# A change to a kernel

A Trainium2 kernel in Tile. Each change is traced through the code before it is run; then its result is given, and at the end why.

## The inputs

From the reference program:

~~~python
D_MODEL = 1024
BATCH = 1
SEQ = 512
DEPTH = 2
N_A_LAYERS = DEPTH // 2
N_B_LAYERS = DEPTH - N_A_LAYERS
N_HEADS = 16
HEAD_DIM = 64
N_KV_GROUPS = 4
HEADS_PER_GROUP = N_HEADS // N_KV_GROUPS
D_FF = 4 * D_MODEL
CONV_WIDTH = 3
CMP_BLOCK = 32
CMP_STRIDE = 16
SEL_BLOCK = 64
SEL_TOP_N = 16
WINDOW = 512
PHI_HIDDEN = 256
N_BUCKETS = 32
MAX_DISTANCE = 128
Q_BLOCK = 128
EPS = 1e-6
NEG_INF = -1e30
FORCED_SCORE = 1e9
kernel_name = "yoco_shortconv_nsa_hybrid"
_drawn_inputs = setup_inputs
def setup_inputs(seed: int = 0) -> dict:
    key = jax.random.key(seed)
    ks = jax.random.split(key, 22)
    f32 = jnp.float32
    D, H, G, dh = D_MODEL, N_HEADS, N_KV_GROUPS, HEAD_DIM
    def nrm(k, shape, scale):
        return jax.random.normal(k, shape, f32) * scale
    return {
        "x": nrm(ks[0], (BATCH, SEQ, D), 1.0),
        "rel_bias": nrm(ks[1], (N_BUCKETS, H), 0.5),
        "norm_mix": 1.0 + nrm(ks[2], (DEPTH, D), 0.1),
        "norm_mlp": 1.0 + nrm(ks[3], (DEPTH, D), 0.1),
        "mlp_w1": nrm(ks[4], (DEPTH, D, D_FF), D ** -0.5),
        "mlp_w2": nrm(ks[5], (DEPTH, D_FF, D), 0.5 * D_FF ** -0.5),
        "a_w_in": nrm(ks[6], (N_A_LAYERS, D, 3 * D), D ** -0.5),
        "a_conv_w": nrm(ks[7], (N_A_LAYERS, CONV_WIDTH, D), CONV_WIDTH ** -0.5),
        "a_w_out": nrm(ks[8], (N_A_LAYERS, D, D), D ** -0.5),
        "kv_norm": 1.0 + nrm(ks[9], (D,), 0.1),
        "w_kv": nrm(ks[10], (D, 6 * G * dh), D ** -0.5),
        "cmp_pe_k": nrm(ks[11], (CMP_BLOCK, dh), 0.1),
        "cmp_pe_v": nrm(ks[12], (CMP_BLOCK, dh), 0.1),
        "phi_k_w1": nrm(ks[13], (CMP_BLOCK * dh, PHI_HIDDEN), (CMP_BLOCK * dh) ** -0.5),
        "phi_k_w2": nrm(ks[14], (PHI_HIDDEN, dh), PHI_HIDDEN ** -0.5),
        "phi_v_w1": nrm(ks[15], (CMP_BLOCK * dh, PHI_HIDDEN), (CMP_BLOCK * dh) ** -0.5),
        "phi_v_w2": nrm(ks[16], (PHI_HIDDEN, dh), PHI_HIDDEN ** -0.5),
        "b_w_qg": nrm(ks[17], (N_B_LAYERS, D, H * dh + 3 * H), D ** -0.5),
        "b_w_o": nrm(ks[18], (N_B_LAYERS, H * dh, D), (H * dh) ** -0.5),
        "final_norm": 1.0 + nrm(ks[19], (D,), 0.1),
    }
def setup_inputs(seed=0):
    import zlib
    import numpy as np
    out = dict(_drawn_inputs(seed))
    spreads = {}
    factors = {'kv_norm': 3.348, 'cmp_pe_k': 8.0, 'cmp_pe_v': 3.63}
    for name, (base, spread) in spreads.items():
        noise = np.random.default_rng([zlib.crc32(name.encode()), seed]).standard_normal(out[name].shape)
        drawn = base * np.exp(spread * noise) if base else spread * noise
        out[name] = __import__('jax').numpy.asarray(drawn.astype(out[name].dtype))
    for name, factor in factors.items():
        out[name] = (out[name] * factor).astype(out[name].dtype)
    return out
~~~

## The kernel

This version passes the check below. Parts that the changes do not touch are left out, as marked.

~~~python
import math
from contextlib import ExitStack
import numpy as np
import concourse.bass as bass
import concourse.tile as tile
from concourse import mybir
from concourse._compat import with_exitstack
F32 = mybir.dt.float32
F16 = mybir.dt.float16
AF = mybir.ActivationFunctionType
OP = mybir.AluOpType
PSUM = bass.MemoryType.PSUM
DRAM = bass.MemoryType.DRAM
S, D, F, H, G, DH = 512, 1024, 4096, 16, 4, 64
EPS = 1e-6
SW = 256.0
# ... lines 17 to 19 left out
SR = 16.0
SQ = 64.0
SK = 4.0
SP = 1024.0
SV = 16.0
SO = 16.0
SL = SQ * SK
# ... lines 27 to 37 left out
def body(ctx, tc, x, rel_bias, norm_mix, norm_mlp, mlp_w1, mlp_w2, a_w_in, a_conv_w, a_w_out,
         kv_norm, w_kv, cmp_pe_k, cmp_pe_v, phi_k_w1, phi_k_w2, phi_v_w1, phi_v_w2,
         b_w_qg, b_w_o, final_norm, ident_c, onehot_c, out):
    nc = tc.nc
    PE, ACT, DVE, POOL = nc.tensor, nc.scalar, nc.vector, nc.gpsimd
# ... lines 43 to 46 left out
    psum = ctx.enter_context(pool("psum", space=PSUM))
    dram = ctx.enter_context(pool("dram", space=DRAM))
    turn = [0]
    def bank(tag, shape=(128, 512)):
        n = {"a": 2, "b": 2, "c": 2, "d": 1, "e": 1}[tag]
        return psum.tile(list(shape), F32, name=tag, bufs=n)
    def acc():
        turn[0] += 1
        return bank("aabbcc"[turn[0] % 6])
    pieces = []
    def cols(w, c0, n, scale, k0=0, kn=8):
        pieces.append((w[k0 * 128:(k0 + kn) * 128, c0:c0 + n].rearrange("(c p) n -> p c n", p=128),
                       (kn, n), scale))
    def up_pair(w, m):
        v = w.rearrange("(c p) (j m n) -> p c j m n", p=128, j=2, n=128)
        for k in (0, 4):
            pieces.append((v[:, k:k + 4, :, m, :], (4, 256), SW))
    def down_blocks(w, p, half):
        v = w.rearrange("(j c p) n -> c p j n", j=2, p=128)
        for c in range(8 * half, 8 * half + 8, 2):
            pieces.append(([v[c + k, :, :, p * 256:(p + 1) * 256] for k in range(2)], None, SW2))
# ... lines 68 to 73 left out
    def block(w, c0, scale=SW, k0=0, kn=8):
        for k in range(k0, k0 + kn, 4):
            cols(w, c0, 256, scale, k, 4)
    v = a_w_in[0].rearrange("(c p) (s n) -> c p s n", p=128, s=3)
    for c in range(8):
        pieces.append((v[c, :, :, 0:256], (3, 256), SW))
    for p in range(1, 4):
        for part in (1, 2, 0):
            block(a_w_in[0], part * D + p * 256)
# ... lines 83 to 100 stand in the diff
            cols(b_w_o[0], p * 256, 256, SW, 2 * g, 4)
    mlp_pieces(1)
    NS, NW, AHEAD, PIECE = 3, 4, 2, 1024
    NS2, NW2, AHEAD2, PIECE2 = 3, 4, 3, 2048
    W_SUMS = ((OP.add, 4, 0, 2), (OP.subtract, 5, 4, 1), (OP.subtract, 6, 1, 0), (OP.subtract, 7, 3, 5))
    R_SUMS = ((OP.subtract, 4, 0, 1), (OP.subtract, 5, 2, 4), (OP.subtract, 6, 2, 0), (OP.subtract, 7, 3, 5))
    PRODUCTS = ((1, 1), (3, 3), (5, 5), (6, 6), (4, 4), (7, 2), (2, 7))
    staged, ready = {}, {}
    pos = {"dma": 0, "cv": 0, "use": 0}
    def blocked(i):
        return pieces[i][1] is None
    def load_piece():
# ... lines 113 to 115 left out
        src, shape, _ = pieces[i]
        if shape is None:
            t = wk[0].tile([128, PIECE2], F32, name="wst2", bufs=NS2)
            for k, u in enumerate(src):
                nc.sync.dma_start(t[:, k * PIECE:k * PIECE + 512].rearrange("p (j n) -> p j n", j=2), u)
        else:
            t = wpool.tile([128, PIECE], F32, name="wst", bufs=NS)
            a, n = shape
            v = t[:, :a * n].rearrange("p (a n) -> p a n", a=a)
            if len(src.shape) == 4:
                v = v.rearrange("p a (j n) -> p a j n", j=2)
                for j in range(2):
                    nc.sync.dma_start(v[:, :, j], src[:, :, j])
            else:
                nc.sync.dma_start(v, src)
        staged[i] = t
        pos["dma"] += 1
    def convert_piece(step=1024):
# ... lines 134 to 136 left out
        _, shape, sc = pieces[i]
        t = staged.pop(i)
        pos["cv"] += 1
        if shape is None:
# ... lines 141 to 143 left out
            hi, lo = (wk[0].tile([128, 2, 7, 128], F16, name=n, bufs=NW2) for n in ("whi2", "wlo2"))
# ... lines 145 to 148 left out
        else:
            a, n = shape
            hi = wpool.tile([128, PIECE], F16, name="whi", bufs=NW)
            lo = wpool.tile([128, PIECE], F16, name="wlo", bufs=NW)
# ... lines 153 to 168 left out
        while i not in ready:
# ... lines 170 to 176 left out
        for _ in gen:
# ... lines 178 to 180 left out
    ones = const.tile([128, 1], F32, name="ones")
    DVE.memset(ones, 1.0)
    zero = const.tile([128, 1], F32, name="zero")
# ... lines 184 to 189 left out
        for _ in range(n):
# ... lines 191 to 194 left out
    ident = const.tile([128, 128], F32, name="ident")
# ... lines 196 to 205 left out
    def load_x(c0, c1):
        hs = slice(c0 * 128, c1 * 128)
# ... lines 208 to 222 left out
    X = const.tile([128, 8, S], F32, name="X")
    vec = const.tile([128, 64], F32, name="vec")
    pv = bank("e")
# ... lines 226 to 229 left out
    def new_split(p, name, bufs=1):
        return tuple(p.tile([128, 8, S], F16, name=name + e, bufs=bufs) for e in "hl")
# ... lines 232 to 239 left out
        ACT.activation(r, ss, AF.Sqrt, bias=eps, scale=1.0 / D)
# ... lines 241 to 244 left out
        DVE.tensor_tensor(t, r, r, op=OP.mult)
        DVE.tensor_tensor(t, t, a, op=OP.mult)
        DVE.scalar_tensor_tensor(r, t, 1.5, r, op0=OP.add, op1=OP.mult)
# ... lines 248 to 255 left out
        ACT.activation(t, p, AF.Copy, scale=scale)
        return t
    class SumSq:
        def __init__(self):
            self.acc = work.tile([128, S], F32, name="ssacc", bufs=1)
            self.n = 0
        def add(self, src):
            if self.n == 0:
                ACT.activation(self.acc, src, AF.Square)
            else:
                q = work.tile([128, S], F32, name="sq", bufs=1)
                ACT.activation(q, src, AF.Square)
                DVE.tensor_tensor(self.acc, self.acc, q, op=OP.add)
            self.n += 1
# ... lines 270 to 275 left out
        PE.matmul(ps, w[0], xs[0], start=start, stop=False)
        PE.matmul(ps, w[0], xs[1], start=False, stop=False)
        PE.matmul(ps, w[1], xs[0], start=False, stop=stop)
    def pair(xs, ps, kn=8, mid=None):
# ... lines 280 to 289 left out
    def ftile(name, bufs=2, n=S):
        return wk[0].tile([128, n], F32, name=name, bufs=bufs)
    def split_to(hi, lo, src, scale=1.0):
        ACT.activation(hi, src, AF.Copy, scale=scale)
        if scale == 1.0:
            DVE.tensor_tensor(lo, src, hi, op=OP.subtract)
        else:
            DVE.scalar_tensor_tensor(lo, src, scale, hi, op0=OP.mult, op1=OP.subtract)
    xs = new_split(wk[0], "x0")
    def x_chunk(c):
        p = bank("de"[c % 2])
        for t in range(4):
            last = PE.transpose(p[:, t * 128:(t + 1) * 128], xt[t][:, c * 128:(c + 1) * 128], ident)
# ... lines 303 to 315 left out
    for p in range(4):
        pc, pu, pb = [], [], []
        if p == 0:
            for dst in (pc, pu, pb):
                dst += [acc(), acc()]
            def first_pairs(dst, w, c):
                part = 1 if dst is pc else 2 if dst is pu else 0
# ... lines 323 to 355 left out
        for dst in (pc, pu, pb):
# ... lines 357 to 392 left out
    for p in range(4):
        po = [acc(), acc()]
# ... lines 395 to 404 left out
    def mlp_up(xs, ss, rh, half, rb):
        turn[0] = 1
        for p in range(8):
            ph = [acc(), acc()]
# ... lines 409 to 424 left out
    def combine(p, acc7, done):
        sc = 1.0 / (SR * SW2)
# ... lines 427 to 429 left out
        both = X[:, 2 * p:2 * p + 2, n2]
# ... lines 431 to 433 left out
        ACT.activation(p1, P1, AF.Copy, scale=sc)
# ... lines 435 to 444 left out
        E.tensor_tensor(both, both, wv, op=OP.add)
# ... lines 446 to 450 left out
    def mlp_down(rh, done, mid=None, last=None):
# ... lines 452 to 484 left out
    def first_half(hp, xs, ss):
        rh = tuple(hp.tile([128, 8, 7, 256], F16, name=n) for n in ("rh", "rl"))
# ... lines 487 to 491 left out
    with pool("hidden_a") as hp:
# ... lines 493 to 496 left out
        def done_a(p):
            for m in range(2):
                ss.add(X[:, 2 * p + m])
            for m in range(2):
                yield
                split_gain(xkv, 2 * p + m, X[:, 2 * p + m], "kv")
        mlp_down(rh, done_a)
    with pool("attn") as ap:
        wk[0] = ap
        xq = new_split(ap, "xq")
        for c in range(8):
            split_gain(xq, c, X[:, c], "mix1")
        KD = ap.tile([128, 2, 2, G, S], F16, name="KD")
        VT = ap.tile([128, 4, 2, 512], F16, name="VT")
        GT = ap.tile([128, 4, 48], F32, name="GT")
        KC = ap.tile([128, 2, G, 32], F16, name="KC")
        VC = ap.tile([128, 2, G, 4, 64], F16, name="VC")
        Qs = {}
        TG, TC = {}, {}
# ... lines 516 to 518 left out
        hmask = const.tile([128, 4], F32, name="hmask")
        DVE.memset(hmask, 0.0)
        for h in range(4):
            DVE.memset(hmask[32 * h:32 * h + 32, h:h + 1], SV / (SR * SW))
        ot = None
        def load_T(g):
            t = ap.tile([128, 4, TW], F32, name="T", bufs=2)
# ... lines 526 to 534 stand in the diff
            nonlocal rbk, rbq, rtok
            r = ss.r
            pr = broadcast_rows(r)
            rbk = row_tile(pr, SK / (SW * SX))
            rbq = row_tile(pr, SQ / 8.0 / (SW * SX))
            rtok = ap.tile([128, 2, 4], F32, name="rtok")
            DVE.tensor_scalar(rtok[:, 0], r, SV / (SW * SX), None, op0=OP.mult)
            DVE.tensor_scalar(rtok[:, 1], r, 1.0 / (SW * SX), None, op0=OP.mult)
        def scaled(ps, rb):
            t = ftile("at_s", 3)
# ... lines 545 to 550 stand in the diff
            po = [abank(), abank()]
            for half in range(2):
                w = next_piece()
                cv = ahead_fine()
                for c in range(4):
                    if mid and (half, c) == (1, 1):
                        mid()
                    for m in range(2):
                        k = 4 * half + c
# ... lines 560 to 566 stand in the diff
            while pos["cv"] < min(pos["use"] + AHEAD, len(pieces)):
                yield from convert_piece(512)
        def keys(br):
            po = yield from gated_pair(xkv, ss.rstd if rbk is None else None)
            if rbk is None:
                rows_after_first()
            for m in range(2):
                t = scaled(po[m], rbk)
                for s in range(2):
                    g, r = 2 * m + s, slice(64 * s, 64 * s + 64)
                    o = slice(64 - 64 * s, 128 - 64 * s)
                    ACT.activation(KD[r, br, 0, g], t[r], AF.Copy)
                    ACT.activation(KD[o, br, 0, g], t[r], AF.Copy)
                    DVE.tensor_tensor(KD[r, br, 1, g], t[r], KD[r, br, 0, g], op=OP.subtract)
                    DVE.tensor_tensor(KD[o, br, 1, g], t[r], KD[r, br, 0, g], op=OP.subtract)
                yield
        def values(br):
            ws = [next_piece(), next_piece()]
            cv = ahead_fine()
            b0, b1 = abank(), abank()
            ps = [b0[:, 0:256], b0[:, 256:512], b1[:, 0:256], b1[:, 256:512]]
            for t in range(4):
                for c in range(8):
                    lx = [u[:, c, t * 128:(t + 1) * 128] for u in xkv]
                    w = ws[c // 4]
                    PE.matmul(ps[t], lx[0], w[0][:, c % 4], start=c == 0, stop=False)
# ... lines 593 to 599 stand in the diff
                lo = VT[:, t, 1, br * 256:br * 256 + 256]
                ACT.activation(hi, ps[t], AF.Copy, scale=rtok[:, 0, t:t + 1])
                DVE.scalar_tensor_tensor(lo, ps[t], rtok[:, 0, t:t + 1], hi, op0=OP.mult, op1=OP.subtract)
            yield
        def gates():
            w = next_piece()
            pg = abank()
            for t in range(4):
                for c in range(8):
                    lx = [u[:, c, t * 128:(t + 1) * 128] for u in xq]
                    o = pg[:, t * 48:(t + 1) * 48]
                    PE.matmul(o, lx[0], w[0][:, c], start=c == 0, stop=False)
                    PE.matmul(o, lx[0], w[1][:, c], start=False, stop=False)
                    PE.matmul(o, lx[1], w[0][:, c], start=False, stop=c == 7)
                yield
            for t in range(4):
                ACT.activation(GT[:, t], pg[:, t * 48:(t + 1) * 48], AF.Sigmoid, bias=zero, scale=rtok[:, 1, t:t + 1])
            DVE.tensor_scalar(GT, GT, SO / (SP * SV), None, op0=OP.mult)
            gc = GT[:, 0].rearrange("p (h b) -> p h b", b=3)[:, :, 0]
            DVE.tensor_scalar(gc, gc, any_, None, op0=OP.mult)
# ... lines 620 to 626 stand in the diff
                    h, r = 2 * m + s, slice(64 * s, 64 * s + 64)
                    o = slice(64 - 64 * s, 128 - 64 * s)
                    ACT.activation(q[r, h], t[r], AF.Copy)
                    POOL.tensor_tensor(q[o, h], t[r], q[r, h], op=OP.subtract)
                yield
            Qs[g] = q
        def raw(which):
            po = yield from gated_pair(xkv)
            kr = ap.tile([128, 2, 8, S], F16, name="big", bufs=1)
            DVE.memset(kr[:, :, 4], 0.0)
            DVE.memset(kr[64:128, :, 0:4, S - 1:S], 0.0)
            for half in range(2):
                at = slice(half, S, 64)
                split_to(kr[:, 0, 4, at], kr[:, 1, 4, at], pet[:, which, 8 * half:8 * half + 8], SK)
            for m in range(2):
                t = ftile("at_s", 3)
# ... lines 643 to 649 stand in the diff
                    nc.sync.dma_start(kr[0:64, :, g, :], hl[r])
                    nc.sync.dma_start(kr[64:128, :, g, 0:S - 32], hl[r, :, 32:S])
                    nc.sync.dma_start(kr[64:128, :, g, S - 32:S - 1], hl[r, :, 1:32])
                yield
            KRs[which] = kr
        KRs = {}
        def phi(which):
            kr = KRs[which]
            ph = [bank("a"), bank("a")]
            for quarter in range(4):
                w = next_piece()
                cv = ahead_fine()
                for c in range(4):
                    cc = 4 * quarter + c
                    at = 64 * (cc % 8) + cc // 8
                    rhs = [kr[:, hl, 0:5, at:at + 31] for hl in range(2)]
                    for m in range(2):
# ... lines 667 to 688 stand in the diff
                        DVE.tensor_copy(w2[i][:, :, d], w[i])
                for m in range(2):
                    mm3(pk[:, 0:128], [u[:, m].rearrange("p a b -> p (a b)") for u in w2],
                        [hs[:, m, i].rearrange("p g j -> p (g j)") for i in range(2)], m == 0, m == 1)
# ... lines 693 to 700 stand in the diff
                for g in range(4):
                    o = pv[:, g * 64:(g + 1) * 64]
                    for m in range(2):
                        lh = [hd[:, m, i, g].rearrange("p h n -> p (h n)") for i in range(2)]
                        PE.matmul(o, lh[0], w[0][:, m], start=m == 0, stop=False)
# ... lines 706 to 712 stand in the diff
                yield
            drain(ahead())
        done = set()
        oT = {}
        ss2 = SumSq()
        xm = None
        def out_proj(g):
            for p in range(4):
                w = next_piece()
                cv = ahead_fine()
                po = [abank(), abank()]
                for c in range(4):
                    for m in range(2):
# ... lines 726 to 732 stand in the diff
                        ss2.add(X[:, 2 * p + m])
                if g == 2:
                    for m in range(2):
                        split_gain(xm, 2 * p + m, X[:, 2 * p + m], "mlp1")
                drain(cv)
# ... lines 738 to 945 stand in the diff
        lead_in[0] = True
        xm = new_split(work, "xs")
        drain(out_proj(2))
    xs = xm
    ss = ss2
    with pool("hidden_b") as hp:
# ... lines 952 to 955 left out
        fng = [work.tile([128, S], F32, name="rb", bufs=3) for _ in range(2)]
        for half in range(2):
            nc.gpsimd.dma_start(fng[half], bass.AP(tensor=final_norm.tensor, offset=final_norm.offset + half * S,
                                                   ap=[[0, 128], [1, S]]))
# ... lines 960 to 963 left out
        def square(v, t, k):
            junk = hp.tile([128, 2, S], F32, name="ml_t", bufs=1)[:, 0, 0:v.shape[1]]
            ACT.activation(junk, v, AF.Square, accum_out=ssf[:, t, k:k + 1])
        def turn_tokens(ps, t, tiles):
            for m, ch in enumerate(tiles):
                PE.transpose(ps[:, m * 128:(m + 1) * 128], X[:, ch, t * 128:(t + 1) * 128], ident)
        def token_major(p, h, tag):
            ps = bank(tag)
            for i in range(2):
                turn_tokens(ps[:, i * 256:(i + 1) * 256], 2 * h + i, (2 * p, 2 * p + 1))
            for i in range(2):
# ... lines 975 to 977 left out
                ACT.activation(o, v, AF.Copy)
                POOL.tensor_tensor(o, o, gains(p), op=OP.mult)
# ... lines 980 to 983 left out
        def done_b(p):
            yield
# ... lines 986 to 1001 left out
        def last_b(acc7, product):
            sc = 1.0 / (SR * SW2)
# ... lines 1004 to 1010 left out
            both = X[:, 6:8, n2]
# ... lines 1012 to 1051 left out
def kernel(**inputs):
# ... lines 1053 to 1059 left out
    for name in _INS + list(consts):
        a = np.ascontiguousarray(consts[name] if name in consts else inputs[name])
        key = name + "_dram"
        arrays[key] = a
        args.append(nc.dram_tensor(key, a.shape, _mybir.dt.from_np(a.dtype), kind="ExternalInput").ap())
    for i, (shape, dt) in enumerate(_OUTS):
        args.append(nc.dram_tensor(f"out_{i}_dram", shape, getattr(_mybir.dt, dt), kind="ExternalOutput").ap())
# ... lines 1067 to 1070 left out
~~~

## The check

Each version is built for the chip and then run in the instruction-level simulator with its race detector on. The run must end, and the outputs must be finite and agree with the reference within bounds. A version can fail by a data race, a semaphore race, a deadlock, NaN or inf, wrong values, a read of memory that it has not written, or a refusal by the build. The simulator fills memory that was never written with NaN and refuses most reads of bytes that still belong to an earlier tile. Tile gives a tile its slot at its first write; tiles of one tag take their slots in the order in which the code first writes them, while other ready work may be reordered; a deadlock over slots is found when the kernel is built.

## Change 1, to the kernel above

~~~diff
--- before.py
+++ after.py
@@ -83,18 +83,20 @@
     for p in range(4):
         block(a_w_out[0], p * 256)
     mlp_pieces(0)
-    for part in (2, 4, 3, 5):
-        block(w_kv, part * 256)
+    block(w_kv, 512)
+    block(b_w_qg[0], 0)
     cols(b_w_qg[0], 1024, 48, SW)
-    block(b_w_qg[0], 0)
+    block(w_kv, 768)
+    block(b_w_qg[0], 256)
+    block(w_kv, 1024)
+    block(w_kv, 1280)
+    block(b_w_qg[0], 512)
     block(w_kv, 0)
-    block(b_w_qg[0], 256)
     block(phi_k_w1, 0, SW, 0, 16)
     cols(phi_k_w2, 0, 64, SW, 0, 2)
     block(w_kv, 256)
     block(phi_v_w1, 0, SW, 0, 16)
     cols(phi_v_w2, 0, 64, SW, 0, 2)
-    block(b_w_qg[0], 512)
     block(b_w_qg[0], 768)
     for g in range(0, 4, 2):
         for p in range(4):
@@ -526,9 +528,9 @@
             nc.scalar.dma_start(t, bass.AP(tensor=ext_d.tensor, offset=ext_d.offset + 4 * g * EXT,
                                            ap=[[1, 128], [EXT, 4], [1, TW]]))
             TG[g] = t
-            c = ap.tile([128, 4, 32], F32, name="Tc", bufs=4)
-            DVE.tensor_copy(c, t[:, :, 0:512:16])
-            TC[g] = c
+            if g % 2 == 0:
+                TC[g // 2] = ap.tile([128, 2, 4, 32], F32, name="Tc", bufs=2)
+            DVE.tensor_copy(TC[g // 2][:, g % 2], t[:, :, 0:512:16])
         load_T(0)
         rbk = rbq = rtok = None
         def rows_after_first():
@@ -545,6 +547,10 @@
             DVE.tensor_tensor(t, ps, rb, op=OP.mult)
             return t
         lead_in = [True]
+        oturn = [0]
+        def obank():
+            oturn[0] += 1
+            return bank("de"[oturn[0] % 2])
         def abank():
             return acc() if lead_in[0] else bank("a")
         def gated_pair(xs, mid=None):
@@ -560,7 +566,7 @@
                         mm3(po[m], [u[:, c, m * 128:(m + 1) * 128] for u in w], [u[:, k] for u in xs],
                             k == 0, k == 7)
                         next(cv, None)
-                        yield
+                        yield 0.65
                 drain(cv)
             return po
         def ahead_fine():
@@ -593,7 +599,7 @@
                     PE.matmul(ps[t], lx[0], w[1][:, c % 4], start=False, stop=False)
                     PE.matmul(ps[t], lx[1], w[0][:, c % 4], start=False, stop=c == 7)
                     next(cv, None)
-                    yield
+                    yield 0.33
             drain(cv)
             for t in range(4):
                 hi = VT[:, t, 0, br * 256:br * 256 + 256]
@@ -620,7 +626,7 @@
             yield
         def queries(g):
             po = yield from gated_pair(xq)
-            q = ap.tile([128, 4, S], F16, name="Q", bufs=3)
+            q = ap.tile([128, 4, S], F16, name="Q", bufs=4)
             for m in range(2):
                 t = scaled(po[m], rbq)
                 for s in range(2):
@@ -643,7 +649,7 @@
                 by_stride = lambda a: a.rearrange("p (b r) -> p r b", r=16)
                 DVE.tensor_tensor(t.rearrange("p (r b) -> p r b", r=16), by_stride(po[m]), by_stride(rbk),
                                   op=OP.mult)
-                hl = ap.tile([128, 2, S], F16, name="kr_hl", bufs=1)
+                hl = ap.tile([128, 4, S], F16, name="kr_hl", bufs=1)[:, 0:2]
                 split_to(hl[:, 0], hl[:, 1], t)
                 for s in range(2):
                     g, r = 2 * m + s, slice(64 * s, 64 * s + 64)
@@ -667,22 +673,25 @@
                         o = ph[m][:, 0:155].rearrange("p (g j) -> p g j", g=5)
                         mm3(o, [u[:, c, m * 128:(m + 1) * 128] for u in w], rhs, cc == 0, cc == 15)
                         next(cv, None)
-                    yield
+                    yield 0.42
                 drain(cv)
             hs = ap.tile([128, 2, 2, G, 32], F16, name="phi_h", bufs=1)
             DVE.memset(hs[:, :, :, :, 31:32], 0.0)
             for m in range(2):
-                bcol = ap.tile([128, 1], F32, name="phi_b", bufs=2)
-                ACT.activation(bcol, ph[m][:, 124:125], AF.Copy, scale=1.0 / (SW * SK))
+                bias = ap.tile([128, 2], F32, name="phi_b", bufs=2)
+                ACT.activation(bias[:, 0:1], ph[m][:, 124:125], AF.Copy)
+                ACT.activation(bias[:, 1:2], ph[m][:, 124:125], AF.Copy, scale=0.5 / (SW * SK))
                 t = ap.tile([128, G, 31], F32, name="phi_t", bufs=2)
-                ACT.activation(t, ph[m][:, 0:124].rearrange("p (g j) -> p g j", g=4), AF.Silu,
-                               bias=bcol, scale=1.0 / (SW * SK))
-                split_to(hs[:, m, 0, :, 0:31], hs[:, m, 1, :, 0:31], t, SR)
+                v = ph[m][:, 0:124].rearrange("p (g j) -> p g j", g=4)
+                ACT.activation(t, v, AF.Tanh, bias=bias[:, 1:2], scale=0.5 / (SW * SK))
+                ACT.activation(t, t, AF.Identity, bias=ones)
+                DVE.scalar_tensor_tensor(t, v, bias[:, 0:1], t, op0=OP.add, op1=OP.mult)
+                split_to(hs[:, m, 0, :, 0:31], hs[:, m, 1, :, 0:31], t, 0.5 * SR / (SW * SK))
             for _ in range(4):
                 yield
             w = next_piece()
             if which == 0:
-                pk = bank("e")
+                pk = bank("c")
                 w2 = [ap.tile([128, 2, 2, 64], F16, name=f"phi_w2{i}") for i in range(2)]
                 for i in range(2):
                     for d in range(2):
@@ -693,8 +702,9 @@
                 split_to(KC[:, 0], KC[:, 1], pk[:, 0:128].rearrange("p (g j) -> p g j", g=4), SK / (SR * SW))
                 yield
             else:
-                pv = bank("e")
-                hd = ap.tile([128, 2, 2, G, 4, 32], F16, name="phi_hd")
+                pv = bank("c")
+                hd = ap.tile([128, 4, S], F16, name="kr_hl", bufs=1).rearrange(
+                    "p (m i) (g h n) -> p m i g h n", m=2, g=G, h=4)
                 for m in range(2):
                     for i in range(2):
                         DVE.tensor_copy(hd[:, m, i], hs[:, m, i][:, :, None, :].to_broadcast([128, G, 4, 32]))
@@ -706,7 +716,7 @@
                         PE.matmul(o, lh[0], w[1][:, m], start=False, stop=False)
                         PE.matmul(o, lh[1], w[0][:, m], start=False, stop=m == 1)
                 for g in range(4):
-                    t = ap.tile([128, 4, 64], F32, name="vc_t", bufs=1)
+                    t = ftile("at_s", 3)[:, 0:256].rearrange("p (h d) -> p h d", h=4)
                     DVE.tensor_tensor(t, pv[:, None, g * 64:(g + 1) * 64].to_broadcast([128, 4, 64]),
                                       hmask[:, :, None].to_broadcast([128, 4, 64]), op=OP.mult)
                     split_to(VC[:, 0, g], VC[:, 1, g], t)
@@ -726,7 +736,7 @@
                         mm3(po[m], [u[:, c, m * 128:(m + 1) * 128] for u in w], [u[:, 2 * g + c] for u in ot],
                             c == 0, c == 3)
                         next(cv, None)
-                        yield
+                        yield 0.65
                 for m in range(2):
                     residual_in(po[m], 2 * p + m, 1.0 / (SO * SW))
                     if g == 2:
@@ -738,208 +748,247 @@
         def marked(name, gen):
             yield from gen
             done.add(name)
-        for k in (marked("ks", keys(0)), marked("kw", keys(1)), values(0), values(1), gates(),
-                  marked("q0", queries(0))):
+        for k in (keys(0), marked("q0", queries(0)), gates()):
             drain(k)
         lead_in[0] = False
-        og = {}
-        parts = {}
-        def add_part(g, qb, t):
-            k = (g, qb)
-            if g not in og:
-                og[g] = ap.tile([128, 4, 256], F32, name="o", bufs=2)
-            if k not in parts:
-                parts[k] = 1
-                return og[g][:, qb], False
-            return og[g][:, qb], True
-        def finish(g, qb):
+        og, parts, keep = {}, {}, {}
+        def add_parts(g, n, qb, src, scale):
+            if (g // 2, qb) not in og:
+                og[g // 2, qb] = ap.tile([128, 2, 256], F32, name="o", bufs=6)
+            dst = og[g // 2, qb][:, g % 2:g % 2 + n].rearrange("p g (h d) -> p (g h) d", d=64)
+            nb, nh = src.shape[1], src.shape[2]
+            was = [parts.get((g + i, qb), 0) for i in range(n)]
+            assert n == 1 or len({w > 0 for w in was}) == 1
+            for i in range(n):
+                parts[g + i, qb] = was[i] + 1
+            flat = lambda u: u.rearrange("p b h d -> p (b h) d")
+            sc = scale[:, :, None].to_broadcast([128, nb * nh, 64])
+            if not was[0] and nb == 1:
+                DVE.tensor_tensor(dst, flat(src), sc, op=OP.mult)
+                return
+            t = ap.tile([128, 512], F32, name="o_t", bufs=1)[:, 0:nb * nh * 64].rearrange(
+                "p (b h d) -> p b h d", b=nb, d=64)
+            DVE.tensor_tensor(flat(t), flat(src), sc, op=OP.mult)
+            if not was[0]:
+                POOL.tensor_tensor(dst, t[:, 0], t[:, 1], op=OP.add)
+            else:
+                for b in range(nb):
+                    POOL.tensor_tensor(dst, dst, t[:, b], op=OP.add)
+        def all_parts(g):
+            return 3 if g < 2 else 2
+        def finish(g, n, qb):
             nonlocal ot
             if ot is None:
                 o16 = ap.tile([128, 2, 8, S], F16, name="big", bufs=1)
                 ot = (o16[:, 0], o16[:, 1])
             p = bank("c")
-            for i in range(2):
-                PE.transpose(p[:, i * 128:(i + 1) * 128], og[g][:, qb, i * 128:(i + 1) * 128], ident)
-            d = [u[:, 2 * g:2 * g + 2, qb * 128:(qb + 1) * 128] for u in ot]
-            split_to(d[0], d[1], p[:, 0:256].rearrange("p (i q) -> p i q", i=2))
-            if qb == 3:
-                done.add(f"o{g}")
-        class Item:
-            def need(self):
-                return []
-        obank = {}
-        class Full(Item):
-            def __init__(self, g, qb, br, h):
-                self.g, self.qb, self.br, self.h = g, qb, br, h
+            for j in range(n):
+                for i in range(2):
+                    PE.transpose(p[:, (2 * j + i) * 128:(2 * j + i + 1) * 128],
+                                 og[g // 2, qb][:, (g + j) % 2, i * 128:(i + 1) * 128], ident)
+            d = [u[:, 2 * g:2 * (g + n), qb * 128:(qb + 1) * 128] for u in ot]
+            split_to(d[0], d[1], p[:, 0:n * 256].rearrange("p (i q) -> p i q", i=2 * n))
+            for j in range(n):
+                finished[g + j] += 1
+            if finished[0] == finished[1] == 4:
+                done.add("o1")
+        finished = [0] * 4
+        class Full:
+            def __init__(self, g, qb, br, heads):
+                self.g, self.qb, self.br, self.heads = g, qb, br, heads
                 self.nb = qb + 1
                 self.nk = 128 * self.nb
+                self.w = self.nk * len(heads)
             def need(self):
-                return [f"q{self.g}"]
+                return [f"q{self.g}"] + (["k1"] if self.br else [])
+            def need3(self):
+                return [f"v{self.br}"]
+            def key(self):
+                return (self.g, self.qb, self.br if self.g < 2 else None)
             def st0(self):
-                g, qb, br, h, nk = self.g, self.qb, self.br, self.h, self.nk
-                if (g, qb) not in obank:
-                    obank[g, qb] = [None, ap.tile([128, 8], F32, name="l", bufs=3)]
-                l = obank[g, qb][1]
+                g, qb, br, nk = self.g, self.qb, self.br, self.nk
+                if self.key() not in keep:
+                    keep[self.key()] = [None, ap.tile([128, 8], F32, name="l", bufs=6)]
+                l = keep[self.key()][1]
                 s = bank("b")
-                q = Qs[g][:, h, qb * 128:(qb + 1) * 128]
-                PE.matmul(s[:, :nk], q, KD[:, br, 0, g, :nk], start=True, stop=False)
-                PE.matmul(s[:, :nk], q, KD[:, br, 1, g, :nk], start=False, stop=True)
+                for j, h in enumerate(self.heads):
+                    q = Qs[g][:, h, qb * 128:(qb + 1) * 128]
+                    o = s[:, j * nk:(j + 1) * nk]
+                    PE.matmul(o, q, KD[:, br, 0, g, :nk], start=True, stop=False)
+                    PE.matmul(o, q, KD[:, br, 1, g, :nk], start=False, stop=True)
                 lg = ftile("at_s", 3)
-                mn = ap.tile([128, 1], F32, name="at_m", bufs=3)
+                mn = ap.tile([128, 4], F32, name="at_m", bufs=3)
+                self.p = ftile("at_p", 3)
                 lo = 128 * qb + PAD
-                DVE.tensor_tensor_reduce(lg[:, :nk], s[:, :nk], TG[g][:, h, lo:lo - nk:-1], -1.0 / SL, 3e38,
-                                         OP.add, OP.min, mn)
-                self.p = ftile("at_p", 3)
-                ACT.activation(self.p[:, :nk], lg[:, :nk], AF.Exp, bias=mn, scale=-1.0,
-                               accum_out=l[:, br * 4 + h:br * 4 + h + 1])
+                for j, h in enumerate(self.heads):
+                    w = slice(j * nk, (j + 1) * nk)
+                    DVE.tensor_tensor_reduce(lg[:, w], s[:, w], TG[g][:, h, lo:lo - nk:-1], -1.0 / SL, 3e38,
+                                             OP.add, OP.min, mn[:, j:j + 1])
+                    ACT.activation(self.p[:, w], lg[:, w], AF.Exp, bias=mn[:, j:j + 1], scale=-1.0,
+                                   accum_out=l[:, br * 4 + h:br * 4 + h + 1])
             def st1(self):
                 pt = bank("c")
-                for b in range(self.nb):
+                for b in range(self.w // 128):
                     PE.transpose(pt[:, b * 128:(b + 1) * 128], self.p[:, b * 128:(b + 1) * 128], ident)
-                self.pt = [ap.tile([128, S], F16, name=n, bufs=3) for n in ("at_ph", "at_pl")]
-                self.ps = pt[:, :self.nk]
-                ACT.activation(self.pt[0][:, :self.nk], self.ps, AF.Copy, scale=SP)
-            def st2(self):
-                DVE.scalar_tensor_tensor(self.pt[1][:, :self.nk], self.ps, SP, self.pt[0][:, :self.nk],
-                                         op0=OP.mult, op1=OP.subtract)
-            def st3(self):
-                g, qb, br, h = self.g, self.qb, self.br, self.h
-                ob = obank[g, qb]
-                if ob[0] is None:
-                    ob[0] = bank("d")
-                o = ob[0][:, (br * 4 + h) * 64:(br * 4 + h) * 64 + 64]
-                vc = slice(br * 256 + g * 64, br * 256 + g * 64 + 64)
-                for b in range(self.nb):
-                    ph, pl = (u[:, b * 128:(b + 1) * 128] for u in self.pt)
-                    PE.matmul(o, ph, VT[:, b, 0, vc], start=b == 0, stop=False)
-                    PE.matmul(o, ph, VT[:, b, 1, vc], start=False, stop=False)
-                    PE.matmul(o, pl, VT[:, b, 0, vc], start=False, stop=b == self.nb - 1)
-                self.last = br == 1 and h == 3
-                if self.last:
-                    rl = ap.tile([128, 8], F32, name="rl", bufs=2)
-                    DVE.reciprocal(rl, ob[1])
-                    gt = GT[:, qb, 12 * g:12 * g + 12].rearrange("p (h b) -> p b h", b=3)[:, 1:3]
-                    DVE.tensor_tensor(rl.rearrange("p (b h) -> p b h", b=2), rl.rearrange("p (b h) -> p b h", b=2),
-                                      gt, op=OP.mult)
-                    t = ap.tile([128, 2, 256], F32, name="o_t", bufs=1)
-                    DVE.tensor_tensor(t.rearrange("p b (h d) -> p (b h) d", d=64),
-                                      ob[0].rearrange("p (e d) -> p e d", d=64),
-                                      rl[:, :, None].to_broadcast([128, 8, 64]), op=OP.mult)
-                    dst, second = add_part(g, qb, None)
-                    if second:
-                        POOL.tensor_tensor(dst, dst, t[:, 0], op=OP.add)
-                        POOL.tensor_tensor(dst, dst, t[:, 1], op=OP.add)
-                    else:
-                        POOL.tensor_tensor(dst, t[:, 0], t[:, 1], op=OP.add)
-                    self.second = second
-            def st4(self):
-                if self.last and self.second:
-                    finish(self.g, self.qb)
-        class Cmp(Item):
-            def __init__(self, g, qb):
-                self.g, self.qb = g, qb
-                self.n = 8 * qb + 8
-            def need(self):
-                return [f"q{self.g}", "cmp"]
-            def st0(self):
-                g, qb, n = self.g, self.qb, self.n
-                s = bank("b")[:, 0:128].rearrange("p (h n) -> p h n", h=4)
-                for h in range(4):
-                    q = Qs[g][:, h, qb * 128:(qb + 1) * 128]
-                    PE.matmul(s[:, h, :n], q, KC[:, 0, g, :n], start=True, stop=False)
-                    PE.matmul(s[:, h, :n], q, KC[:, 1, g, :n], start=False, stop=True)
-                lg = ap.tile([128, 4, 32], F32, name="c_s", bufs=2)
-                i = 8 * qb + 7
-                tv = TC[g][:, :, i::-1] if i - n < 0 else TC[g][:, :, i:i - n:-1]
-                DVE.tensor_tensor(lg[:, :, :n], s[:, :, :n], tv, op=OP.add)
-                mx = ap.tile([128, 4], F32, name="c_m", bufs=2)
-                DVE.tensor_reduce(mx, lg[:, :, :n], axis=mybir.AxisListType.X, op=OP.max)
-                DVE.tensor_tensor(lg[:, :, :n], lg[:, :, :n], mx[:, :, None].to_broadcast([128, 4, n]),
-                                  op=OP.subtract)
-                self.p = ap.tile([128, 4, 32], F32, name="c_p", bufs=3)
-                if n < 32:
-                    POOL.memset(self.p[:, :, n:], 0.0)
-                ACT.activation(self.p[:, :, :n], lg[:, :, :n], AF.Exp, bias=zero, scale=1.0 / SL)
-                self.l = ap.tile([128, 4], F32, name="c_l", bufs=5)
-                DVE.tensor_reduce(self.l, self.p[:, :, :n], axis=mybir.AxisListType.X, op=OP.add)
-            def st1(self):
-                pt = bank("c")
-                PE.transpose(pt[:, 0:128], self.p.rearrange("p h n -> p (h n)"), ident)
-                self.pt = [ap.tile([128, 128], F16, name=n, bufs=3) for n in ("c_ph", "c_pl")]
-                self.ps = pt[:, 0:128]
+                self.pt = [ap.tile([128, S], F16, name=n, bufs=3)[:, :self.w] for n in ("at_ph", "at_pl")]
+                self.ps = pt[:, :self.w]
                 ACT.activation(self.pt[0], self.ps, AF.Copy, scale=SP)
             def st2(self):
                 DVE.scalar_tensor_tensor(self.pt[1], self.ps, SP, self.pt[0], op0=OP.mult, op1=OP.subtract)
             def st3(self):
-                g, qb = self.g, self.qb
-                po = bank("e")[:, 0:256]
-                vc = [VC[:, i, g].rearrange("p h d -> p (h d)") for i in range(2)]
-                PE.matmul(po, self.pt[0], vc[0], start=True, stop=False)
-                PE.matmul(po, self.pt[0], vc[1], start=False, stop=False)
-                PE.matmul(po, self.pt[1], vc[0], start=False, stop=True)
-                rl = ap.tile([128, 4], F32, name="rlc", bufs=2)
-                DVE.reciprocal(rl, self.l)
-                gt = GT[:, qb, 12 * g:12 * g + 12].rearrange("p (h b) -> p h b", b=3)[:, :, 0]
-                DVE.tensor_tensor(rl, rl, gt, op=OP.mult)
-                dst, second = add_part(g, qb, None)
-                d3 = dst.rearrange("p (h d) -> p h d", d=64)
-                p3 = po.rearrange("p (h d) -> p h d", d=64)
-                r3 = rl[:, :, None].to_broadcast([128, 4, 64])
-                if second:
-                    t = ap.tile([128, 256], F32, name="oc_t", bufs=2)
-                    DVE.tensor_tensor(t.rearrange("p (h d) -> p h d", d=64), p3, r3, op=OP.mult)
-                    POOL.tensor_tensor(dst, dst, t, op=OP.add)
+                g, qb, br = self.g, self.qb, self.br
+                k = keep[self.key()]
+                if k[0] is None:
+                    k[0] = obank()
+                vc = slice(br * 256 + g * 64, br * 256 + g * 64 + 64)
+                for j, h in enumerate(self.heads):
+                    o = k[0][:, (br * 4 + h) * 64:(br * 4 + h) * 64 + 64]
+                    for b in range(self.nb):
+                        at = j * self.nk + b * 128
+                        ph, pl = (u[:, at:at + 128] for u in self.pt)
+                        PE.matmul(o, ph, VT[:, b, 0, vc], start=b == 0, stop=False)
+                        PE.matmul(o, ph, VT[:, b, 1, vc], start=False, stop=False)
+                        PE.matmul(o, pl, VT[:, b, 0, vc], start=False, stop=b == self.nb - 1)
+                if self.heads[-1] == 3 and (br == 1 or g < 2):
+                    b0, nb = (br, 1) if g < 2 else (0, 2)
+                    by = lambda u: u.rearrange("p (b h) -> p b h", h=4)
+                    rl = ap.tile([128, 8], F32, name="rl", bufs=2)[:, 0:4 * nb]
+                    gt = GT[:, qb, 12 * g:12 * g + 12].rearrange("p (h b) -> p b h", b=3)[:, 1 + b0:1 + b0 + nb]
+                    DVE.tensor_tensor(by(rl), gt, by(k[1][:, 4 * b0:4 * (b0 + nb)]), op=OP.divide)
+                    add_parts(g, 1, qb, k[0][:, 256 * b0:256 * (b0 + nb)].rearrange(
+                        "p (b h d) -> p b h d", b=nb, d=64), rl)
+                    self.last = parts[g, qb] == all_parts(g)
                 else:
-                    DVE.tensor_tensor(d3, p3, r3, op=OP.mult)
-                self.second = second
+                    self.last = False
             def st4(self):
-                if self.second:
-                    finish(self.g, self.qb)
-        def full(g):
-            return [Full(g, qb, br, h) for qb in range(4) for br in range(2) for h in range(4)]
-        def cmps(g):
-            return [Cmp(g, qb) for qb in range(4)]
-        items = full(0) + full(1) + cmps(0) + cmps(1) + full(2) + cmps(2) + cmps(3) + full(3)
+                if self.last:
+                    finish(self.g, 1, self.qb)
+        class Cmp:
+            def __init__(self, gp, qb):
+                self.gp, self.qb = gp, qb
+                self.n = 8 * qb + 8
+            def need(self):
+                return [f"q{2 * self.gp}", f"q{2 * self.gp + 1}", "cmp"]
+            def need3(self):
+                return []
+            def st0(self):
+                gp, qb, n = self.gp, self.qb, self.n
+                s = bank("b")[:, 0:256].rearrange("p (h n) -> p h n", h=8)
+                for j in range(8):
+                    g, h = 2 * gp + j // 4, j % 4
+                    q = Qs[g][:, h, qb * 128:(qb + 1) * 128]
+                    PE.matmul(s[:, j, :n], q, KC[:, 0, g, :n], start=True, stop=False)
+                    PE.matmul(s[:, j, :n], q, KC[:, 1, g, :n], start=False, stop=True)
+                lg = ftile("at_s", 3)[:, 0:256].rearrange("p (h n) -> p h n", h=8)
+                i = 8 * qb + 7
+                tc_ = TC[gp].rearrange("p g h n -> p (g h) n")
+                tv = tc_[:, :, i::-1] if i - n < 0 else tc_[:, :, i:i - n:-1]
+                DVE.tensor_tensor(lg[:, :, :n], s[:, :, :n], tv, op=OP.add)
+                mx = ap.tile([128, 8], F32, name="c_m", bufs=2)
+                DVE.tensor_reduce(mx, lg[:, :, :n], axis=mybir.AxisListType.X, op=OP.max)
+                DVE.tensor_tensor(lg[:, :, :n], lg[:, :, :n], mx[:, :, None].to_broadcast([128, 8, n]),
+                                  op=OP.subtract)
+                self.p = ftile("at_p", 3)[:, 0:256].rearrange("p (h n) -> p h n", h=8)
+                if n < 32:
+                    POOL.memset(self.p[:, :, n:], 0.0)
+                ACT.activation(self.p[:, :, :n], lg[:, :, :n], AF.Exp, bias=zero, scale=1.0 / SL)
+                self.l = ap.tile([128, 8], F32, name="c_l", bufs=4)
+                DVE.tensor_reduce(self.l, self.p[:, :, :n], axis=mybir.AxisListType.X, op=OP.add)
+            def st1(self):
+                pt = bank("c")
+                for j in range(2):
+                    PE.transpose(pt[:, j * 128:(j + 1) * 128],
+                                 self.p[:, 4 * j:4 * j + 4].rearrange("p h n -> p (h n)"), ident)
+                self.pt = [ap.tile([128, S], F16, name=n, bufs=3)[:, 0:256] for n in ("at_ph", "at_pl")]
+                self.ps = pt[:, 0:256]
+                ACT.activation(self.pt[0], self.ps, AF.Copy, scale=SP)
+            def st2(self):
+                DVE.scalar_tensor_tensor(self.pt[1], self.ps, SP, self.pt[0], op0=OP.mult, op1=OP.subtract)
+            def st3(self):
+                gp, qb = self.gp, self.qb
+                po = obank()
+                for j in range(2):
+                    ph, pl = (u[:, j * 128:(j + 1) * 128] for u in self.pt)
+                    vc = [VC[:, i, 2 * gp + j].rearrange("p h d -> p (h d)") for i in range(2)]
+                    o = po[:, j * 256:(j + 1) * 256]
+                    PE.matmul(o, ph, vc[0], start=True, stop=False)
+                    PE.matmul(o, ph, vc[1], start=False, stop=False)
+                    PE.matmul(o, pl, vc[0], start=False, stop=True)
+                rl = ap.tile([128, 8], F32, name="rlc", bufs=2)
+                gt = GT[:, qb, 24 * gp:24 * gp + 24].rearrange("p (h b) -> p h b", b=3)[:, :, 0]
+                DVE.tensor_tensor(rl, gt, self.l, op=OP.divide)
+                src = po.rearrange("p (b h d) -> p b h d", b=1, d=64)
+                gs = [2 * gp, 2 * gp + 1]
+                if len({parts.get((g, qb), 0) > 0 for g in gs}) == 1:
+                    add_parts(2 * gp, 2, qb, src, rl)
+                else:
+                    for j, g in enumerate(gs):
+                        add_parts(g, 1, qb, src[:, :, 4 * j:4 * j + 4], rl[:, 4 * j:4 * j + 4])
+                self.last = [g for g in gs if parts[g, qb] == all_parts(g)]
+            def st4(self):
+                if self.last:
+                    finish(self.last[0], len(self.last), self.qb)
+        def heads_of(qb):
+            n = max(1, 4 >> qb) if qb < 2 else 1
+            return [tuple(range(h, h + n)) for h in range(0, 4, n)]
+        def branch(g, br):
+            return [Full(g, qb, br, hs) for qb in range(4) for hs in heads_of(qb)]
+        def both(g, order):
+            return [Full(g, qb, br, hs) for qb in order for br in range(2) for hs in heads_of(qb)]
+        def mixed(items, extra, start, step):
+            r = []
+            for i, it in enumerate(items):
+                k, m = divmod(i - start, step)
+                if i >= start and m == 0 and k < len(extra):
+                    r.append(extra[k])
+                r.append(it)
+            assert len(r) == len(items) + len(extra)
+            return r
+        A = branch(0, 0) + branch(1, 0) + branch(0, 1) + branch(1, 1)
+        B = mixed(both(2, (0, 1, 2, 3)), [Cmp(0, qb) for qb in range(4)], 10, 3)
+        C = mixed(both(3, (3, 2, 1, 0)), [Cmp(1, qb) for qb in (3, 2, 1, 0)], 4, 4)
+        items = A + B + C
+        at_item = {len(A) - 7: lambda: load_T(2), len(A) + 1: lambda: load_T(3)}
+        load_T(1)
         def background():
+            yield from marked("v0", values(0))
+            yield from marked("q1", queries(1))
+            yield from marked("k1", keys(1))
+            yield from marked("v1", values(1))
+            yield from marked("q2", queries(2))
             yield from raw(0)
-            yield from marked("q1", queries(1))
             yield from phi(0)
             yield from raw(1)
             yield from marked("cmp", phi(1))
-            yield from marked("q2", queries(2))
             yield from marked("q3", queries(3))
             while "o1" not in done:
                 yield "wait"
             yield from out_proj(0)
         bg = background()
-        def run_bg(n):
-            for _ in range(n):
-                if next(bg, "end") in ("wait", "end"):
-                    return
+        def ensure(names):
+            for k in names:
+                while k not in done:
+                    if next(bg, "end") in ("wait", "end"):
+                        raise RuntimeError(k)
         lead = {1: 2, 2: 3, 3: 4, 4: 6}
         credit = 0.0
         for i in range(len(items) + 6):
             if i < len(items):
-                it = items[i]
-                for k in it.need():
-                    while k not in done:
-                        if next(bg, "end") == "end":
-                            raise RuntimeError(k)
-                if isinstance(it, Full):
-                    if it.g not in TG:
-                        load_T(it.g)
-                    if (it.qb, it.br, it.h) == (2, 0, 0) and it.g < 3 and it.g + 1 not in TG:
-                        load_T(it.g + 1)
-                elif it.g not in TC:
-                    load_T(it.g)
-                it.st0()
-            credit += 1.7 if i < 64 else 0.9
-            while credit >= 1.0:
-                run_bg(1)
-                credit -= 1.0
+                ensure(items[i].need())
+                at_item.get(i, lambda: None)()
+                items[i].st0()
+            credit += 1.25 if "q3" not in done else 0.9
+            while credit > 0.0:
+                u = next(bg, "end")
+                if u in ("wait", "end"):
+                    credit = 0.0
+                else:
+                    credit -= u or 0.1
             for s in (1, 2, 3, 4):
                 j = i - lead[s]
                 if 0 <= j < len(items):
+                    if s == 3:
+                        ensure(items[j].need3())
                     getattr(items[j], f"st{s}")()
         for _ in bg:
             pass
~~~

### Trace

1. Hunks in order.
- Pieces: the weight queue is reordered.
- load_T: `Tc` becomes [128,2,4,32] with bufs=2.
- `obank()` alternates PSUM tags d and e.
- Yields now carry costs.
- `Q` goes to bufs=4.
- `kr_hl` widens to [128,4,S] and is viewed through `[:, 0:2]`.
- phi: Silu becomes Tanh, Identity and a product. `pk` and `pv` move to tag c, `hd` to tag `kr_hl`, and `vc_t` to `at_s`.
- Attention: `add_parts`, `finish`, `Full` with several heads, and `Cmp` over two groups. `o` has bufs=6, `o_t` bufs=1, `l` bufs=6. Item order comes from `branch`, `both` and `mixed`, and `at_item`, `ensure` and the credit rule are new.

2. Does the piece order match the consumers? keys(0) takes w_kv 512, q0 takes qg 0, and gates take the 48 columns. The background then takes 768 (values 0), qg 256, 1024 (keys 1), 1280 (values 1), qg 512, w_kv 0, phi_k, 256, phi_v and qg 768. Its generators run in that order, then out_proj. They match. `ensure` cannot meet "wait" early, because q3 comes before the wait loop.

3. Are T and Tc reads after writes? load_T(0) and load_T(1) fill `TC[0]`. len(A) is 4*11 = 44. load_T(2) runs at item 37. Group 0's last item is branch(0,1), ending at index 32, so its T slot can free. load_T(3) runs at item 45, after group 1's last st0 at 43. `TC[1]` is complete before Cmp(1,·) in C. Nothing is left open here.

4. The phi arithmetic: silu(x) = 0.5·x·(1+tanh(x/2)), with x = (v+b)/(SW·SK). The Tanh uses scale 0.5/(SW·SK) and a bias of 0.5·b/(SW·SK). The product is (v + b)·(tanh+1), and the split scale 0.5·SR/(SW·SK) gives SR·silu. Only `v` comes from PSUM in that DVE instruction, so the one-PSUM-input rule holds. The values are right.

5. `kr_hl` and `big`: the order is hl of raw(0) (two tiles), hl of raw(1), then `hd`. Each is consumed before the next is needed. `hd` has 4·512 = 2048 fp16 per partition, and the view 2·2·4·4·32 = 2048 agrees. `ot` takes `big` at the first finish. That finish needs "cmp", so both kr tiles are already consumed.

6. Space: Q adds 4096 B, kr_hl 2048, and o goes from 8192 to 12288. Removed are phi_hd 4096, vc_t 1024, oc_t 2048 and the c_s, c_p, c_ph, c_pl group of 4096. The net is about −1 KiB, so no growth threatens.

7. Now the PSUM banks d and e, one slot each. A Full key takes its bank at its first st3 (`if k[0] is None: k[0] = obank()`) and keeps it until the item with `self.heads[-1] == 3` is multiplied out by DVE. In A a key has at most 4 items and no Cmp among them. Keys therefore follow one another e, d, e, d, and each bank's previous key is finished two keys back. A is clean.

8. B by hand. heads_of(0) gives 1 item, heads_of(1) gives 2, and heads_of(2) and heads_of(3) give 4 each. both(2, (0,1,2,3)) has qb0 at 0..1, qb1 at 2..5, qb2 at 6..13 and qb3 at 14..21, 22 in all. `mixed(..., 10, 3)` inserts Cmps before i = 10, 13, 16 and 19. Since i=19 is in range, the length assert holds.

9. Bank calls in st3 order: every st3 has lead 4, so item order is kept.
- Item 6, key (2,2,None), takes bank X. For g ≥ 2 the key covers both branches, so X is held through item 13 (br 1, head 3).
- Cmp(0,0), before item 10, takes the other bank, Y.
- Cmp(0,1), before item 13, takes X again.
- At that point item 13 still has to write `k[0]` and DVE still has to read it.

The new X tile gets its slot at its first matmul, which must wait for the release of the (2,2) tile.

10. Can reordering rescue it? Suppose the scheduler runs item 13's matmuls ahead of Cmp(0,1)'s. Its inputs come from at_ph and at_pl with three slots: Cmp(0,1) holds one and item 13 another, so that part can run. The release of X then needs item 13's DVE multiply in add_parts. There g=2, nb=2 and was=[0], so `if not was[0] and nb == 1` is false and it writes `o_t`, bufs=1.

11. Does Cmp(0,1) use `o_t` too? parts[0,1] and parts[1,1] are both 2 after A (branches 0 and 1). `len({...}) == 1` therefore sends it to add_parts(0, 2, 1, ...) with was=[2,2], and it also writes `o_t`. Its code comes before item 13's. Tiles of one tag are first written in code order, so item 13's `o_t` must come after Cmp(0,1)'s. Cmp(0,1)'s `o_t` write reads `po` in X, whose matmuls wait for X, which waits for item 13's multiply, which waits for Cmp(0,1)'s `o_t`. The ring closes whatever order is chosen.

12. The same shape appears again at qb3. Key (2,3) takes Y at item 14, Cmp before 16 takes X, and Cmp before 19 takes Y, while items 19..21 remain. C differs: Cmps stand before 4, 8, 12 and 16, with keys at 0..7, 8..15, 16..19 and 20..21. Each long key contains just one Cmp, so C has no such ring.

13. Remaining places: `o` has 6 slots. (0,0..3), (1,0) and (1,1) fill them, and (1,2) needs (0,0) finished. Cmp(0,0) stands at B position 10 and its finish at step 16, while item 13 (position 15) has st3 at step 19. That order is fine. `at_p` for Cmp is 256 wide, the memset covers n..32, and the transposes read written bytes.

14. Weighing: steps 9 to 11 give a slot cycle independent of timing, found as the schedule is built. No data race or wrong value can be met before it. The forecast is a deadlock over banks d/e and `o_t`, at Cmp(0,1) against the last item of key (2,2).

Verdict before the run: it deadlocks (chance of passing: 4 in 100).

### Result

The version deadlocked.

~~~text
DeadlockException: Deadlock detected!
Tile e_7944 (needed by I-7945, InstMatmult from kernel.py::914) is waiting for a slot of tag 'e' (without tag= or offset=, a tile's tag is its name) of pool 'psum' (bufs=1); all of that tag's slots are held by e_7634.
Tile whi_8761 (needed by I-8763, InstActivation from kernel.py::158) is waiting for a slot of tag 'whi' (without tag= or offset=, a tile's tag is its name) of pool 'weights' (bufs=4); all of that tag's slots are held by whi_7585, whi_7719, whi_8299, whi_8503.
Tile at_s_8165 (needed by I-8168, InstCustomDveAnt from kernel.py::825) is waiting for a slot of tag 'at_s' (without tag= or offset=, a tile's tag is its name) of pool 'attn' (bufs=3); all of that tag's slots are held by at_s_8069, at_s_8102, at_s_8131.
Tile at_p_8074 (needed by I-8075, InstActivation from kernel.py::894) is waiting for a slot of tag 'at_p' (without tag= or offset=, a tile's tag is its name) of pool 'attn' (bufs=3); all of that tag's slots are held by at_p_7961, at_p_7993, at_p_8028.
Tile b_8221 (needed by I-8222, InstMatmult from kernel.py::817) is waiting for a slot of tag 'b' (without tag= or offset=, a tile's tag is its name) of pool 'psum' (bufs=2); all of that tag's slots are held by b_8162, b_8192.
Tile wst_8834 (needed by I-8835, InstDMACopy from kernel.py::132) is waiting for a slot of tag 'wst' (without tag= or offset=, a tile's tag is its name) of pool 'weights' (bufs=3); all of that tag's slots are held by wst_7775, wst_8364, wst_8594.
If the tiles on a line above must be live at the same time, raise bufs= for their tag or give some of them another tag.
  line 1116, in kernel: with _tile.TileContext(nc) as tc:
~~~

## Trying a fix

Steps 9 to 11 found it. Bank X is tag 'e': call 19 of `obank()` gives it to key (2,2), likely e_7634, and call 21 asks it again for Cmp(0,1), likely e_7944. `Cmp` must take the bank that the open key does not hold, without advancing the turn.

~~~diff
--- before.py
+++ after.py
@@ -907,5 +907,5 @@
             def st3(self):
                 gp, qb = self.gp, self.qb
-                po = obank()
+                po = bank("ed"[oturn[0] % 2])
                 for j in range(2):
                     ph, pl = (u[:, j * 128:(j + 1) * 128] for u in self.pt)
~~~

Only keys now advance `oturn`, and keys do not overlap in item order, so the other bank's last key or Cmp is always multiplied out earlier in the code. Key (2,3) gets the same treatment, and the Cmp placement stays, so `o` slots still free in order. Two Cmps in one key now share one slot in sequence. The risk left is a fault behind the deadlock, such as a value or a race in the new attention arithmetic. Chance of passing: 85 in 100.

The patched version was refused by the build.

~~~text
DOES NOT COMPILE: (TensorTensor: I-5090)Source Kernel "kernel:"File "kernel.py",line 857 [INTERNAL_ERROR] [NCC_IXCG966] Instruction engine check failed (DVE)
 6# 0x000056469D46859B in bin/walrus_driver
[cut]
~~~

### A second try, on top of the first

The first fault is gone: the schedule now builds, and a refusal that the deadlock hid shows. The log is cut, but its head names TensorTensor I-5090 at kernel.py line 857, with NCC_IXCG966, an engine check failed on DVE. Counted on from the matmul at 817 and the reduce at 825, both named in the first message, line 857 is `DVE.tensor_tensor(by(rl), gt, by(k[1][...]), op=OP.divide)` in `Full.st3`. Its operands are SBUF tiles, as in the old multiply by the gates; the new part is `OP.divide`, so that operation is the likely cause. `Cmp.st3` has the same slip in its `rl`. A repair must form gate over sum with operations that the earlier version built with: `reciprocal`, then `OP.mult`, at both places.

~~~diff
--- before.py
+++ after.py
@@ -855,5 +855,6 @@
                     rl = ap.tile([128, 8], F32, name="rl", bufs=2)[:, 0:4 * nb]
                     gt = GT[:, qb, 12 * g:12 * g + 12].rearrange("p (h b) -> p b h", b=3)[:, 1 + b0:1 + b0 + nb]
-                    DVE.tensor_tensor(by(rl), gt, by(k[1][:, 4 * b0:4 * (b0 + nb)]), op=OP.divide)
+                    DVE.reciprocal(rl, k[1][:, 4 * b0:4 * (b0 + nb)])
+                    DVE.tensor_tensor(by(rl), by(rl), gt, op=OP.mult)
                     add_parts(g, 1, qb, k[0][:, 256 * b0:256 * (b0 + nb)].rearrange(
                         "p (b h d) -> p b h d", b=nb, d=64), rl)
@@ -917,5 +918,6 @@
                 rl = ap.tile([128, 8], F32, name="rlc", bufs=2)
                 gt = GT[:, qb, 24 * gp:24 * gp + 24].rearrange("p (h b) -> p h b", b=3)[:, :, 0]
-                DVE.tensor_tensor(rl, gt, self.l, op=OP.divide)
+                DVE.reciprocal(rl, self.l)
+                DVE.tensor_tensor(rl, rl, gt, op=OP.mult)
                 src = po.rearrange("p (b h d) -> p b h d", b=1, d=64)
                 gs = [2 * gp, 2 * gp + 1]
~~~

The reciprocal followed by a multiply is the form that the version before the change used, on the same kind of tiles, and no `OP.divide` is left in the printed lines. The slice read for `rl` covers only the columns that its key filled, so no unwritten sum is read. No tile or slot is added. What remains is a second refusal behind the first, or a wrong value in code not yet run. Chance of passing: 87 in 100.

The patched version passed the check.

The run confirms that the version now builds without `OP.divide` and that the outputs agree; the patched version was not run on a chip. The patch cures both faults. It gives up Cmps alternating over d and e inside one key and the single division instruction. Both divisions were replaced together, so the one in `Cmp.st3` is not proven to be refused. The first try's "without advancing the turn" is too strong: with one Cmp per key, placed as in C, a Cmp may advance the turn and the ring is still avoided.

## Why change 1 failed

The rule that closes the ring is in the check: tiles of one tag are first written in code order. The deadlock message does not name `o_t`, so that link is likely. Before the change, Cmp used `bank("e")` and Full used `bank("d")`, so no Cmp waited for a Full key's bank.

The second fault is of another kind: the build checks each instruction against its engine, and an instruction can be scheduled and still be refused there. The runs bear out that DVE's TensorTensor is refused with `OP.divide` in `Full.st3`. The earlier version was protected by `DVE.reciprocal` and a multiply.

On a chip. The build stops while the instructions are being ordered, so no program exists and nothing reaches a chip.

The trace in hindsight. Steps 8 to 11 decided the deadlock and hold: the Cmp placement, the bank turns and the `o_t` order. The result settles the wait on tag e, but not the `o_t` link. The second ring of step 12, Cmp(0,3) against key (2,3) on d, is not named in the message. The patched version does not have it, since Cmp no longer calls `obank()` and takes the bank that the open key does not hold.

Steps 1 and 13 pass over the new `OP.divide` lines, so the trace did not see the refusal that the deadlock hid.

To carry over. When a change lets short-lived tiles join a bank alternation with tiles held over several items, count the turns through the real item order. Check whether any holder meets its own bank again before its last use, and whether a shared tag such as `o_t`, whose tiles are first written in code order, forbids that last use from going first. Check each newly used operation against its engine as well, because a deadlock can hide a later refusal.
